# Transformer block with three mixing branches, gated convolutional feed-forward, final norm

A Trainium2 kernel in Tile, and a series of changes to it. Each change is traced through the code, then its result is given.

The kernel streams 150 weight pieces from HBM into `raw` tiles, splits each into a float32r high and low part, and forms every projection from three matmul passes over the split operands. Work that is not a projection, such as the local attention, the memory attention, the retention branch and the norms, is registered with `at(p, fn)` and issued by `tick()` after piece `p`, so it interleaves with the projections. PSUM is divided into tags `mm` (3 banks), `sps` (2), `tps` (2) and `yps` (1), and short-lived SBUF results share eight `w2` slots; a slot passes on when the last reader of its tile is done. The three branch outputs are gated and merged, projected, added to the input as `hT`, and passed through a gated convolutional feed-forward. The last stage transposes `hT` into the five `groups` tiles with `start` set on each first transpose, accumulates the `down` products on top, and normalises each token row into `hN` before the output DMAs.

## The inputs

The reference program's inputs, by name, type and shape:

~~~text
x: float32 [1, 256, 1024]
mem: float32 [1, 256, 1024]
g_mix: float32 [1, 1024]
w_in: float32 [1, 1024, 7168]
rel_bias: float32 [32, 8]
ret_gn_gain: float32 [1, 512]
g_mem: float32 [1, 1024]
w_mem_kv: float32 [1, 1024, 1024]
w_br_attn: float32 [1, 512, 1024]
w_br_ret: float32 [1, 512, 1024]
w_br_mem: float32 [1, 512, 1024]
w_out: float32 [1, 1024, 1024]
g_ffn: float32 [1, 1024]
w_up: float32 [1, 1024, 5632]
conv_w: float32 [1, 3, 5632]
conv_b: float32 [1, 5632]
w_down: float32 [1, 2816, 1024]
g_final: float32 [1024]
~~~

## The kernel

This version passes the check below.

~~~python
from collections import defaultdict
from contextlib import ExitStack
import numpy as np
import concourse.bass as bass
import concourse.tile as tile
from concourse import mybir
from concourse._compat import with_exitstack
FT = mybir.dt.float32
FR = mybir.dt.float32r
AF = mybir.ActivationFunctionType
OP = mybir.AluOpType
AX = mybir.AxisListType
P = 128
D = 1024
T = 256
KD = D // P
DFF = 2816
NF = DFF // P
EPS = 1e-6
NEG = -1e30
G_MEM, G_FFN, CONV_W, CONV_B = 0, 8, 16, 16 + 3 * 2 * NF
NPAR = CONV_B + 2 * NF
C_ID, C_COS, C_SIN, C_DEC, C_QIN, C_KOUT = 0, 128, 384, 640, 1152, 1664
NCONST = 1668
NREL = 384
NQ = 150
LA = 3
WARM = 16
PASSES = ((0, 0), (0, 1), (1, 0))
DEFER = 4
LAST = 3
@with_exitstack
def block_kernel(ctx, tc, w, xt, mt, xr, mr, par, cst, onehot, relb, gng, gfin, out):
    nc = tc.nc
    pool = lambda name, **k: ctx.enter_context(tc.tile_pool(name=name, bufs=1, **k))
    consts = pool("consts")
    rawp = pool("raw")
    wsp = pool("wsplit")
    act = pool("act")
    psp = pool("ps", space=bass.MemoryType.PSUM)
    dram = pool("dram", space=bass.MemoryType.DRAM)
    mixes = ExitStack()
    mix = mixes.enter_context(tc.tile_pool(name="mix", bufs=1))
    ctx.enter_context(tc.manual_schedule())
    def mm_ps():
        return psp.tile([P, 512], FT, name="mm", bufs=3)
    def s_ps():
        return psp.tile([P, 512], FT, name="sps", bufs=2)
    def t_ps():
        return psp.tile([P, 512], FT, name="tps", bufs=2)
    def y_ps():
        return psp.tile([P, 512], FT, name="yps", bufs=1)
    def raw8():
        return rawp.tile([P, 2048], FT, name="raw", bufs=4)
    def big8():
        return act.tile([P, 8 + 2048], FT, name="big8", bufs=2)
    def act16():
        return act.tile([P, 2, KD, T], FR, name="act16", bufs=2)
    def w2():
        return act.tile([P, 512], FT, name="w2", bufs=8)
    def qk_tile():
        return mix.tile([P, 4, T], FT, name="qk", bufs=2)
    def v_tile():
        return mix.tile([P, 2, 512], FT, name="vv", bufs=3)
    def yt_tile():
        return mix.tile([P, 2, 4, T], FR, name="yt", bufs=4)
    def kt(a):
        return a.rearrange("p (k t) -> p k t", t=T)
    def kt2(a):
        return a.rearrange("p (t d) -> p t d", d=D)
    def heads(a):
        return a.rearrange("p (h c) -> p h c", c=P)
    def bc2(a):
        return a[:, None, :].to_broadcast([P, 2, T])
    works = defaultdict(list)
    def at(p, fn, *args):
        works[p].append((fn, args))
    def tick():
        for fn, args in works.pop(count["used"] - 1, ()):
            fn(*args)
    raws, pieces = [], []
    count = {"used": 0}
    def load_ahead(n):
        while len(raws) < min(n, NQ // 2):
            raws.append(raw8())
            nc.sync.dma_start(raws[-1], w[len(raws) - 1])
    def piece_tiles():
        pieces.append((wsp.tile([P, 1024], FR, name="whi", bufs=4),
                       wsp.tile([P, 1024], FR, name="wlo", bufs=4)))
    def split_cols(q, a, b):
        hi, lo = pieces[q]
        r = raws[q // 2][:, 1024 * (q % 2) + a:1024 * (q % 2) + b]
        nc.scalar.copy(hi[:, a:b], r)
        nc.vector.tensor_tensor(out=lo[:, a:b], in0=r, in1=hi[:, a:b].bitcast(FT), op=OP.subtract)
    def piece():
        while len(pieces) < min(NQ, count["used"] + 1 + LA):
            q = len(pieces)
            load_ahead(q // 2 + 3)
            piece_tiles()
            split_cols(q, 0, 1024)
        count["used"] += 1
        return pieces[count["used"] - 1]
    def split_to(dst, s, src):
        nc.scalar.copy(dst[:, 0, s], src)
        nc.vector.tensor_tensor(out=dst[:, 1, s], in0=src, in1=dst[:, 0, s].bitcast(FT), op=OP.subtract)
    def proj_b(src, evac):
        ps = [mm_ps(), mm_ps()]
        for i in range(4):
            hi, lo = piece()
            for kk in range(2):
                k = 2 * i + kk
                wh, wl = hi[:, 512 * kk:512 * kk + 512], lo[:, 512 * kk:512 * kk + 512]
                for t in range(2):
                    xh, xl = src[:, 0, k, P * t:P * t + P], src[:, 1, k, P * t:P * t + P]
                    nc.tensor.matmul(ps[t], xh, wh, start=(k == 0), stop=False)
                    nc.tensor.matmul(ps[t], xl, wh, start=False, stop=False)
                    nc.tensor.matmul(ps[t], xh, wl, start=False, stop=(k == KD - 1))
            tick()
        for t in range(2):
            evac(t, ps[t])
    def unit(p, hi, lo, o, step, src, nk):
        order = [(k, a, b) for k in range(nk - 2) for a, b in PASSES]
        order += [(k, a, 0) for k in (nk - 2, nk - 1) for a in (0, 1)] + [(k, 0, 1) for k in (nk - 2, nk - 1)]
        for i, (k, a, b) in enumerate(order):
            wk = (hi, lo)[a][:, o + step * k:o + step * k + P]
            nc.tensor.matmul(p, wk, src[:, b, k], start=(i == 0), stop=(i == len(order) - 1))
    def proj_a(src, banks=1):
        ps = [mm_ps() for b in range(banks)]
        for f in range(2):
            hi, lo = piece()
            unit(ps[f % banks][:, T * f:T * f + T], hi, lo, 0, P, src, KD)
            tick()
        return kt(ps[0]) if banks == 1 else [kt(p)[:, f] for f, p in enumerate(ps)]
    def rsqrt(dst, ss, n, scale):
        v = act.tile([P, 2], FT, name="rs", bufs=3)
        nc.vector.tensor_scalar(v[:, :n], ss, scale, EPS, op0=OP.mult, op1=OP.add)
        nc.gpsimd.tensor_tensor(out=dst, in0=v[:, :n], in1=mhalf[:, :n], op=OP.pow)
    def gained(dst, k, src, g):
        nc.scalar.activation(dst[:, 0, k], src, AF.Copy, scale=g)
        nc.vector.scalar_tensor_tensor(dst[:, 1, k], src, g, dst[:, 0, k].bitcast(FT), op0=OP.mult, op1=OP.subtract)
    class Norm:
        def __init__(self, name, src, g, acc=None):
            self.src, self.g, self.acc = src, g, acc
            self.name = name
            self.col = consts.tile([P, 2], FT, name=name + "r")
            self.row = consts.tile([P, T], FT, name="nrow", bufs=2)
            self.out, self.tm = None, {}
        def squares(self, tok):
            self.ss = consts.tile([P, 2], FT, name=self.name + "s")
            for t in range(2):
                v = tok[:, D * t:D * t + D]
                nc.scalar.activation(v, v, AF.Square, accum_out=self.ss[:, t:t + 1])
        def factor_col(self):
            if self.acc is None:
                rsqrt(self.col, self.ss, 2, 1.0 / D)
                return
            ps = t_ps()
            for t in range(2):
                nc.tensor.matmul(ps[:, t:t + 1], self.acc[:, 0, P * t:P * t + P], one, start=True, stop=True)
            rsqrt(self.col, ps[:, 0:2], 2, 1.0 / D)
        def factor_row(self):
            ps = t_ps()
            for t in range(2):
                nc.tensor.transpose(ps[:, P * t:P * t + P], self.col[:, t:t + 1].to_broadcast([P, P]), ident)
            nc.vector.tensor_copy(self.row, ps[:, :T])
        def scaled(self, i):
            self.tm[i] = kt(w2())
            nc.gpsimd.tensor_tensor(out=self.tm[i], in0=self.src[:, 2 * i:2 * i + 2], in1=bc2(self.row), op=OP.mult)
        def split(self, i):
            if i == 0:
                self.out = act16()
            tm = self.tm.pop(i)
            for f in range(2):
                k = 2 * i + f
                gained(self.out, k, tm[:, f], self.g[:, k:k + 1])
        def set(self, col, row, scaled, split):
            at(col, self.factor_col)
            at(row, self.factor_row)
            for i in range(4):
                at(scaled, self.scaled, i)
                at(split + i, self.split, i)
    xs = big8()
    xf = kt(xs[:, 8:])
    for i in range(2):
        raws.append(raw8())
    w0, w1 = raws
    nc.scalar.dma_start(xs[:, :8 + T], xt[:, :8 + T])
    for a in (0, 512):
        nc.sync.dma_start(w0[:, a:a + 512], w[0, :, a:a + 512])
    nc.sync.dma_start(xs[:, 8 + T:8 + 2 * T], xt[:, 8 + T:8 + 2 * T])
    nc.sync.dma_start(w0[:, 1024:], w[0, :, 1024:])
    for i in range(2):
        a = 8 + 2 * T * (i + 1)
        nc.sync.dma_start(xs[:, a:a + 2 * T], xt[:, a:a + 2 * T])
        nc.sync.dma_start(w1[:, 1024 * i:1024 * i + 1024], w[1, :, 1024 * i:1024 * i + 1024])
    nc.sync.dma_start(xs[:, 8 + 6 * T:], xt[:, 8 + 6 * T:])
    load_ahead(3)
    ct = consts.tile([P, NCONST], FT, name="ct")
    ident = ct[:, C_ID:C_ID + P]
    nc.sync.dma_start(ct[:, :P], cst[:, :P])
    load_ahead(4)
    def token_rows(src):
        tok = raw8()
        nc.sync.dma_start(kt2(tok), src.rearrange("(t p) d -> p t d", p=P))
        return tok
    xtok = token_rows(xr)
    pr = consts.tile([P, NPAR], FT, name="pr")
    nc.sync.dma_start(pr, par)
    mhalf = consts.tile([P, 2], FT, name="mhalf")
    nc.vector.memset(mhalf, -0.5)
    one = consts.tile([P, 1], FT, name="one")
    nc.vector.memset(one, 1.0)
    zero = consts.tile([P, T], FR, name="zero")
    nc.vector.tensor_scalar(zero, mhalf[:, 0:1].to_broadcast([P, T]), 0.0, None, op0=OP.mult)
    nc.scalar.activation(act.tile([P, 2], FT, name="rs", bufs=3), mhalf, AF.Copy)
    wps = t_ps()
    for i in range(WARM):
        nc.tensor.matmul(wps[:, :T], zero[:, :P], zero, start=True, stop=True)
    xg = act16()
    nx = Norm("nx", xf, xs)
    def gain_x(k):
        gained(xg, k, xf[:, k], xs[:, k:k + 1])
    for k in range(LA):
        gain_x(k)
        piece_tiles()
        for a in (0, 512) if k == 0 else (0,):
            split_cols(k, a, a + (512 if k == 0 else 1024))
    def plain_v(dst):
        return lambda t, ps: nc.scalar.copy(dst[:, t], ps)
    vr, gr = v_tile(), v_tile()
    first = [(vr, 0, mm_ps()), (vr, 1, mm_ps()), (gr, 0, mm_ps()), (gr, 1, s_ps())]
    at(4, nx.squares, xtok)
    nx.set(6, 7, 7, 9)
    for k in range(KD):
        if k + LA < KD:
            gain_x(k + LA)
        hi, lo = piece()
        for g in (first[:2], first[2:]) if k < KD - 1 else [[b] for b in first]:
            for a, b in PASSES:
                for dst, t, ps in g:
                    o = 0 if dst is vr else 512
                    nc.tensor.matmul(ps, xg[:, b, k, P * t:P * t + P], (hi, lo)[a][:, o:o + 512],
                                     start=(k == 0 and a == b), stop=(k == KD - 1 and a == 1))
        tick()
    for dst, t, ps in first:
        nc.scalar.copy(dst[:, t], ps)
    ms = big8()
    mf = kt(ms[:, 8:])
    nm = Norm("nm", mf, pr[:, G_MEM:G_MEM + KD])
    def load_mem():
        nc.sync.dma_start(ms[:, 8:], mt)
        at(count["used"] + 2, nm.squares, token_rows(mr))
    at(9, load_mem)
    nm.set(15, 16, 16, 18)
    rb_sb = consts.tile([32, 8], FT, name="rb_sb")
    nc.sync.dma_start(rb_sb, relb)
    oh_sb = w2()[:32, :NREL]
    nc.sync.dma_start(oh_sb, onehot)
    hank = mix.tile([P, 8, 384], FT, name="hank", bufs=1)
    rel_d = dram.tile([8, NREL], FT, name="rel_d")
    tb = w2()[:8, :NREL]
    def rel_bias():
        ps = t_ps()
        nc.tensor.matmul(ps[:8, :NREL], rb_sb, oh_sb, start=True, stop=True)
        nc.vector.tensor_copy(tb, ps[:8, :NREL])
        nc.vector.memset(tb[:, :127], NEG)
    def rel_skew():
        base = rel_d[0:1, 0:1]
        for c0, n in ((0, 128), (128, 256)):
            nc.sync.dma_start(hank[:, :, c0:c0 + n],
                              bass.AP(tensor=base.tensor, offset=base.offset,
                                      ap=[[1, P], [NREL, 8], [1, n]]))
    at(9, rel_bias)
    at(11, nc.sync.dma_start, rel_d, tb)
    at(13, nc.sync.dma_start, ct[:, P:], cst[:, P:])
    at(12, rel_skew)
    qa, ka, va = qk_tile(), qk_tile(), v_tile()
    for dst in (qa, ka):
        for u in range(2):
            def late(d=dst[:, 2 * u:2 * u + 2], ps=proj_a(xg)):
                nc.vector.tensor_tensor(out=d, in0=ps, in1=bc2(nx.row), op=OP.mult)
            at(count["used"], late)
    xn = nx.out
    proj_b(xn, plain_v(va))
    ya = yt_tile()
    asc = 64 ** -0.5
    mo = {}
    halves = ((1, slice(0, 256)), (0, slice(256, 384)))
    def moba_s(i):
        mo["s"] = sps = [s_ps(), s_ps(), t_ps(), t_ps()]
        for f in range(2):
            for q, k, o in ((slice(128, 256), 256, 0), (slice(0, 128), 128, 256)):
                for hh in range(2):
                    pp = slice(64 * hh, 64 * hh + 64)
                    nc.tensor.matmul(sps[2 * f + hh][:, o:o + k], qa[pp, 2 * i + f, q], ka[pp, 2 * i + f, :k],
                                     start=True, stop=True)
    def moba_b(h):
        sp, sb = mo["s"][h % 4], w2()
        nc.vector.scalar_tensor_tensor(sb[:, :384], sp[:, :384], asc, hank[:, h, ::-1], op0=OP.mult, op1=OP.add)
        mx = act.tile([P, 2], FT, name="amx", bufs=4)
        for t, s in halves:
            nc.vector.tensor_reduce(out=mx[:, t:t + 1], in_=sb[:, s], axis=AX.X, op=OP.max, negate=True)
        mo["p", h] = sb, mx
    def moba_e(h):
        sb, mx = mo["p", h]
        sm = act.tile([P, 2], FT, name="asm", bufs=2)
        for t, s in halves:
            nc.scalar.activation(sb[:, s], sb[:, s], AF.Exp, bias=mx[:, t:t + 1], accum_out=sm[:, t:t + 1])
        mo["p", h] = sb, sm
    def moba_n(h):
        sb, sm = mo["p", h]
        ri = act.tile([P, 2], FT, name="ari", bufs=2)
        nc.vector.reciprocal(ri, sm)
        for t, s in halves:
            nc.vector.tensor_scalar(sb[:, s], sb[:, s], ri[:, t:t + 1], None, op0=OP.mult)
    def moba_t(h):
        sb, tp, pt = mo.pop(("p", h))[0], t_ps(), w2()
        nc.tensor.transpose(tp[:, 0:128], sb[:, 256:384], ident)
        nc.tensor.transpose(tp[:, 128:256], sb[:, 0:128], ident)
        nc.tensor.transpose(tp[:, 256:384], sb[:, 128:256], ident)
        nc.scalar.copy(pt[:, :384], tp[:, :384])
        mo["t", h] = pt
    def moba_v(i):
        mo["y"] = y_ps()
        for f in range(2):
            o = T * f
            for j, a in enumerate((0, 128)):
                for hh in range(2):
                    h = 4 * i + 2 * f + hh
                    src = mo["t", h][:, 0:256] if j == 0 else mo["t", h][:, 256:384]
                    nc.tensor.matmul(mo["y"][64 * hh:64 * hh + 64, o + a:o + 256], va[:, j, 64 * h:64 * h + 64],
                                     src, start=(j == 0), stop=(j == 1))
    def moba_y(i):
        split_to(ya, slice(2 * i, 2 * i + 2), kt(mo["y"]))
    for i in range(2):
        b = 20 + 8 * i
        at(b, moba_s, i)
        at(b + 8, moba_v, i)
        at(b + 9, moba_y, i)
        for j in range(4):
            at(b + 4 + j, moba_t, 4 * i + j)
            at(b + 2 + j, moba_n, 4 * i + j)
            at(b + 1 + j, moba_e, 4 * i + j)
            at(b + j, moba_b, 4 * i + j)
    qm, km = yt_tile(), yt_tile()
    vm = act.tile([P, 8 + 2048], FR, name="big8", bufs=2)[:, 8:].rearrange("p (a m f) -> p a m f", a=2, m=2)
    for u in range(2):
        split_to(qm, slice(2 * u, 2 * u + 2), proj_a(xn))
    for u in range(2):
        split_to(km, slice(2 * u, 2 * u + 2), proj_a(nm.out))
    proj_b(nm.out, lambda t, ps: split_to(vm, t, ps))
    ym = yt_tile()
    msc = 128 ** -0.5
    me = {}
    def mem_s(h):
        sp, pm = s_ps(), kt(w2())
        for t in range(2):
            for i, (a, b) in enumerate(PASSES):
                nc.tensor.matmul(sp[:, T * t:T * t + T], qm[:, a, h, P * t:P * t + P], km[:, b, h],
                                 start=(i == 0), stop=(i == 2))
        mx, neg = [act.tile([P, 2], FT, name=n, bufs=2) for n in ("mmx", "mnm")]
        nc.vector.tensor_reduce(out=mx[:, :, None], in_=kt(sp), axis=AX.X, op=OP.max)
        nc.vector.tensor_scalar(neg, mx, -msc, None, op0=OP.mult)
        me["p", h] = pm, sp, neg
    def mem_e(h):
        pm, sp, neg = me["p", h]
        sm = act.tile([P, 2], FT, name="msm", bufs=2)
        for t in range(2):
            nc.scalar.activation(pm[:, t], sp[:, T * t:T * t + T], AF.Exp, bias=neg[:, t:t + 1],
                                 scale=msc, accum_out=sm[:, t:t + 1])
        me["p", h] = pm, sm
    def mem_n(h):
        pm, sm = me["p", h]
        ri = act.tile([P, 2], FT, name="mri", bufs=2)
        nc.vector.reciprocal(ri, sm)
        for t in range(2):
            nc.vector.tensor_scalar(pm[:, t], pm[:, t], ri[:, t:t + 1], None, op0=OP.mult)
    def mem_t(h):
        pm, tp = me.pop(("p", h))[0], t_ps()
        pt = act.tile([P, 2, 512], FR, name="pt", bufs=1)
        for m in range(2):
            for t in range(2):
                nc.tensor.transpose(tp[:, T * m + P * t:T * m + P * t + P], pm[:, t, P * m:P * m + P], ident)
        split_to(pt, slice(0, 512), tp)
        me["t", h] = pt
    def mem_v(h):
        if h % 2 == 0:
            me["y"] = y_ps()
        o = T * (h % 2)
        for m in range(2):
            for i, (a, b) in enumerate(PASSES):
                nc.tensor.matmul(me["y"][:, o:o + T], vm[:, a, m, P * h:P * h + P], me["t", h][:, b, T * m:T * m + T],
                                 start=(m == 0 and i == 0), stop=(m == 1 and i == 2))
    def mem_y(i):
        split_to(ym, slice(2 * i, 2 * i + 2), kt(me["y"]))
    for h in range(4):
        b = 34 + 3 * h
        at(b + 4, mem_v, h)
        if h % 2 == 1:
            at(b + 5, mem_y, h // 2)
        at(b + 3, mem_t, h)
        at(b + 2, mem_n, h)
        at(b + 1, mem_e, h)
        at(b, mem_s, h)
    cos, sin = ct[:, C_COS:C_COS + T], ct[:, C_SIN:C_SIN + T]
    gnb = mix.tile([P, 8, 384], FT, name="hank", bufs=1).rearrange("p h c -> p (h c)")[:, :512]
    at(34, nc.sync.dma_start, gnb, bass.AP(tensor=gng.tensor, offset=gng.offset, ap=[[0, P], [1, 512]]))
    qr, kr = qk_tile(), qk_tile()
    for dst in (qr, kr):
        for u in range(2):
            ps = proj_a(xn)
            d, tmp = dst[:, 2 * u:2 * u + 2], kt(w2())
            nc.vector.tensor_tensor(out=d, in0=ps, in1=bc2(cos), op=OP.mult)
            for a, b in ((0, 64), (64, 0)):
                nc.vector.tensor_tensor(out=tmp[a:a + 64], in0=ps[b:b + 64],
                                        in1=sin[b:b + 64, None, :].to_broadcast([64, 2, T]), op=OP.mult)
            nc.gpsimd.tensor_tensor(out=d, in0=d, in1=tmp, op=OP.add)
    yr = yt_tile()
    dec = ct[:, C_DEC:C_DEC + 512]
    qin = ct[:, C_QIN:C_QIN + 512]
    re = {}
    def ret_k():
        re["k"] = act.tile([P, 4], FT, name="rk", bufs=1)
        nc.vector.tensor_scalar(re["k"], ct[:, C_KOUT:C_KOUT + 4], nx.col[:, 0:1], None, op0=OP.mult)
    def ret_x():
        sp, sd = s_ps(), w2()
        for h in range(4):
            nc.tensor.matmul(sp[:, P * h:P * h + P], kr[:, h, 0:P], qr[:, h, P:T], start=True, stop=True)
        for h in range(4):
            o = slice(P * h, P * h + P)
            nc.vector.scalar_tensor_tensor(sd[:, o], sp[:, o], re["k"][:, h:h + 1], qin[:, o], op0=OP.mult, op1=OP.mult)
        re["x"] = heads(sd)
    def ret_gate(t):
        re["g", t] = w2()
        nc.scalar.activation(re["g", t], gr[:, t], AF.Sigmoid, scale=nx.col[:, t:t + 1])
    def ret_gain(t):
        nc.vector.scalar_tensor_tensor(gr[:, t], gr[:, t], nx.col[:, t:t + 1], re.pop(("g", t)), op0=OP.mult, op1=OP.mult)
        nc.gpsimd.tensor_tensor(out=gr[:, t], in0=gr[:, t], in1=gnb, op=OP.mult)
    def ret_s(n):
        sp, c = s_ps(), slice(P * n, P * n + P)
        for h in range(4):
            nc.tensor.matmul(sp[:, P * h:P * h + P], kr[:, h, c], qr[:, h, c], start=True, stop=True)
        sd = w2()
        nc.vector.scalar_tensor_tensor(sd, sp, nx.col[:, n:n + 1], dec, op0=OP.mult, op1=OP.mult)
        re["sd", n] = heads(sd)
    def ret_y(n):
        yp, sd = y_ps(), re.pop(("sd", n))
        for h in range(4):
            o = slice(P * h, P * h + P)
            nc.tensor.matmul(yp[:, o], sd[:, h], vr[:, n, o], start=True, stop=(n == 0))
            if n == 1:
                nc.tensor.matmul(yp[:, o], re["x"][:, h], vr[:, 0, o], start=False, stop=True)
        bs = act.tile([P, 4, 6], FT, name="bs", bufs=1)
        mv = act.tile([P, 4, 2], FT, name="mv", bufs=1)
        rg = act.tile([P, 4], FT, name="rg", bufs=1)
        for h in range(4):
            nc.vector.bn_stats(bs[:, h], yp[:, P * h:P * h + P])
            nc.vector.bn_aggr(mv[:, h], bs[:, h])
        for i in range(2):
            rsqrt(rg[:, 2 * i:2 * i + 2], mv[:, 2 * i:2 * i + 2, 1], 2, 1.0)
        re["y", n] = yp, mv, rg
    def ret_n(n):
        yp, mv, rg = re.pop(("y", n))
        yn = heads(w2())
        for h in range(4):
            nc.vector.tensor_scalar(yn[:, h], yp[:, P * h:P * h + P], mv[:, h, 0:1], rg[:, h:h + 1],
                                    op0=OP.subtract, op1=OP.mult)
        nc.vector.tensor_mul(yn, yn, heads(gr[:, n]))
        re["n", n] = yn
    def ret_t(n):
        yn = re.pop(("n", n))
        if n == 0:
            re["t"] = [t_ps(), t_ps()]
        for h in range(4):
            o = T * (h % 2) + P * n
            nc.tensor.transpose(re["t"][h // 2][:, o:o + P], yn[:, h], ident)
    def ret_split(i):
        split_to(yr, slice(2 * i, 2 * i + 2), kt(re["t"][i]))
    for p, fn, *args in ((41, ret_k), (43, ret_gate, 0), (44, ret_gain, 0), (45, ret_s, 0),
                         (46, ret_gate, 1), (46, ret_y, 0), (47, ret_gain, 1), (48, ret_n, 0), (49, ret_s, 1), (50, ret_x),
                         (51, ret_t, 0), (51, ret_y, 1), (53, ret_n, 1), (55, ret_t, 1),
                         (56, ret_split, 0), (57, ret_split, 1)):
        at(p + 3, fn, *args)
    x2 = {}
    def load_x():
        x2["x"] = kt(raw8())
        nc.sync.dma_start(x2["x"], xt[:, 8:].rearrange("p (k t) -> p k t", t=T))
    at(70, load_x)
    mrg = kt(big8()[:, 8:])
    for bi, y in enumerate((ya, ym, yr)):
        for fp in range(4):
            z = proj_a(xn)
            hi, lo = piece()
            sg = kt(w2())
            nc.scalar.activation(sg, z, AF.Sigmoid)
            last = (bi, fp) == (2, 3)
            bps = [mm_ps() for f in range(1 + last)]
            for f in range(2):
                unit(bps[f * last][:, T * f:T * f + T], hi, lo, P * f, T, y, 4)
            bp = kt(bps[0])
            tick()
            m = mrg[:, 2 * fp:2 * fp + 2]
            if bi == 0:
                nc.vector.tensor_tensor(out=m, in0=bp, in1=sg, op=OP.mult)
            elif bi == 1:
                tm = kt(w2())
                nc.vector.tensor_tensor(out=tm, in0=bp, in1=sg, op=OP.mult)
                nc.gpsimd.tensor_tensor(out=m, in0=m, in1=tm, op=OP.add)
            else:
                if fp == 0:
                    mh = act16()
                tms = [w2()[:, :T] for f in range(2)]
                for f in range(2):
                    nc.vector.tensor_tensor(out=tms[f], in0=kt(bps[f * last])[:, f], in1=sg[:, f], op=OP.mult)
                    nc.vector.tensor_tensor(out=tms[f], in0=m[:, f], in1=tms[f], op=OP.add)
                for f in range(2):
                    split_to(mh, 2 * fp + f, tms[f])
    hg = act16()
    hT = kt(big8()[:, 8:])
    mixes.close()
    ffn = pool("ffn")
    nh = Norm("nh", hT, pr[:, G_FFN:G_FFN + KD], kt(w2()))
    for u in range(4):
        ps = proj_a(mh, 2)
        s = slice(2 * u, 2 * u + 2)
        for k in (2 * u, 2 * u + 1):
            nc.vector.tensor_tensor(out=hT[:, k], in0=ps[k % 2], in1=x2["x"][:, k], op=OP.add)
        for k in (2 * u, 2 * u + 1):
            gained(hg, k, hT[:, k], nh.g[:, k:k + 1])
        sq = nh.acc if u == 0 else kt(w2())
        nc.scalar.activation(sq, hT[:, s], AF.Square)
        if u:
            nc.vector.tensor_tensor(out=nh.acc, in0=nh.acc, in1=sq, op=OP.add)
        if u == 3:
            nc.vector.tensor_tensor(out=nh.acc[:, 0], in0=nh.acc[:, 0], in1=nh.acc[:, 1], op=OP.add)
    hN = ffn.tile([P, 2, D], FT, name="hN")
    groups = {}
    def residual():
        groups[0] = [(0, 512, t_ps()), (512, 1024, t_ps())]
        groups[1] = [(0, 512, s_ps()), (512, 768, y_ps()), (768, 1024, s_ps())]
        for t in range(2):
            for a, b, ps in groups[t]:
                for c in range(a, b, P):
                    nc.tensor.matmul(ps[:, c - a:c - a + P], hT[:, c // P, P * t:P * t + P], ident,
                                     is_transpose=True, start=(c == a), stop=False)
    U0 = 84
    nh.set(U0 + 1, U0 + 2, U0 + 2, U0 + 3)
    at(U0 + 43, residual)
    gfb = ffn.tile([P, D], FT, name="gfb")
    nc.sync.dma_start(gfb, bass.AP(tensor=gfin.tensor, offset=gfin.offset, ap=[[0, P], [1, D]]))
    ah = ffn.tile([P, 2, NF, T], FR, name="ah")
    acs = {}
    def cw(i, f):
        return pr[:, CONV_W + i * 2 * NF + f:CONV_W + i * 2 * NF + f + 1]
    def conv(f, ps):
        acs[f] = ac = kt(w2())
        for i in range(2):
            c = f + NF * i
            nc.scalar.activation(ac[:, i], ps[:, i], AF.Identity, bias=pr[:, CONV_B + c:CONV_B + c + 1],
                                 scale=cw(2, c))
        for s in (1, 2):
            for i in range(2):
                c = f + NF * i
                nc.vector.scalar_tensor_tensor(ac[:, i, s:], ps[:, i, :T - s], cw(2 - s, c), ac[:, i, s:],
                                               op0=OP.mult, op1=OP.add)
    def gate(f):
        ac = acs[f]
        nc.scalar.activation(ac[:, 0], ac[:, 0], AF.Gelu)
        nc.vector.tensor_mul(ac[:, 0], ac[:, 0], ac[:, 1])
    def keep(f):
        split_to(ah, f, acs.pop(f)[:, 0])
    for f in range(NF):
        ps = proj_a(hg if f < DEFER else nh.out)
        p = count["used"]
        if f < DEFER:
            def late(ps=ps, f=f, us=kt(w2())):
                nc.vector.tensor_tensor(out=us, in0=ps, in1=bc2(nh.row), op=OP.mult)
                at(U0 + 7 + 10 * f, conv, f, us)
            at(p, late)
            p = U0 + 7 + 10 * f
        else:
            conv(f, ps)
        at(p + 1, gate, f)
        at(p + 2, keep, f)
    def down(f, hi, lo, t, a, b, ps):
        xh, xl = ah[:, 0, f, P * t:P * t + P], ah[:, 1, f, P * t:P * t + P]
        p = ps[:, :b - a]
        nc.tensor.matmul(p, xh, hi[:, a:b], start=False, stop=False)
        nc.tensor.matmul(p, xl, hi[:, a:b], start=False, stop=False)
        nc.tensor.matmul(p, xh, lo[:, a:b], start=False, stop=(f == NF - 1))
    for f in range(NF - LAST):
        hi, lo = piece()
        for t in range(2):
            for g in groups[t]:
                down(f, hi, lo, t, *g)
        tick()
    ws = [piece() for _ in range(LAST)]
    assert not works, (list(works), count)
    outv = out.rearrange("(t p) d -> p t d", p=P)
    ros, sums = [], [[], []]
    def finish_sum(t, i):
        for j in range(LAST):
            down(NF - LAST + j, *ws[j], t, *groups[t][i])
    def square(t, i):
        a, b, ps = groups[t][i]
        ss = act.tile([P, 1], FT, name="oss", bufs=4)
        nc.scalar.activation(w2()[:, :b - a], ps[:, :b - a], AF.Square, accum_out=ss)
        v = act.tile([P, 1], FT, name="osv", bufs=4)
        nc.vector.tensor_scalar(v, ss, 1.0 / D, sums[t][i - 1] if i else EPS, op0=OP.mult, op1=OP.add)
        sums[t].append(v)
    def gain(t, i):
        a, b, ps = groups[t][i]
        nc.vector.tensor_tensor(out=hN[:, t, a:b], in0=ps[:, :b - a], in1=gfb[:, a:b], op=OP.mult)
    def factor(t):
        ros.append(act.tile([P, 1], FT, name="ro", bufs=2))
        nc.gpsimd.tensor_tensor(out=ros[t], in0=sums[t][-1], in1=mhalf[:, :1], op=OP.pow)
    def finish(t, done):
        if done < D:
            a, b, ps = groups[t][-1]
            nc.vector.scalar_tensor_tensor(hN[:, t, a:b], ps[:, :b - a], ros[t], gfb[:, a:b], op0=OP.mult, op1=OP.mult)
        nc.vector.tensor_scalar(hN[:, t, 512:done], hN[:, t, 512:done], ros[t], None, op0=OP.mult)
        nc.scalar.activation(hN[:, t, :512], hN[:, t, :512], AF.Copy, scale=ros[t])
        nc.sync.dma_start(outv[:, t, 512:], hN[:, t, 512:])
        nc.scalar.dma_start(outv[:, t, :512], hN[:, t, :512])
    for i in range(2):
        finish_sum(0, i)
        square(0, i)
        gain(0, i)
    factor(0)
    finish_sum(1, 0)
    finish(0, D)
    square(1, 0)
    gain(1, 0)
    finish_sum(1, 1)
    square(1, 1)
    gain(1, 1)
    finish_sum(1, 2)
    square(1, 2)
    factor(1)
    finish(1, 768)
def _constants():
    f = np.float32
    c = np.zeros((P, NCONST), f)
    c[:, C_ID:C_ID + P] = np.eye(P, dtype=f)
    half = 64
    inv = np.power(f(10000.0), -np.arange(half, dtype=f) / f(half)).astype(f)
    ang = (np.arange(T, dtype=f)[:, None] * inv).astype(f)
    cos, sin = np.cos(ang).astype(f).T, np.sin(ang).astype(f).T
    c[:half, C_COS:C_COS + T] = cos
    c[half:, C_COS:C_COS + T] = cos
    c[:half, C_SIN:C_SIN + T] = sin
    c[half:, C_SIN:C_SIN + T] = -sin
    lg = np.log1p(-np.power(2.0, -5.0 - np.arange(4)))
    i = np.arange(P)
    d = i[None, :] - i[:, None]
    ks = 128 ** -0.5
    for h in range(4):
        c[:, C_DEC + P * h:C_DEC + P * h + P] = np.where(d >= 0, np.exp(lg[h] * np.maximum(d, 0)), 0.0) * ks
        c[:, C_QIN + P * h:C_QIN + P * h + P] = np.exp(lg[h] * (i + 1.0))[None, :]
        c[:, C_KOUT + h] = np.exp(lg[h] * (P - 1.0 - i)) * ks
    dist = np.arange(NREL) - 127
    df = np.maximum(dist, 1).astype(f)
    large = 16 + (np.log(df / f(16)) / f(np.log(2048 / 16)) * f(16)).astype(np.int32)
    b = np.where(dist < 16, np.maximum(dist, 0), np.minimum(large, 31))
    onehot = (np.arange(32)[:, None] == b[None, :]).astype(f)
    return c, onehot
def _weights(i):
    q = []
    def cols(w, c0, n, step=128):
        for c in range(c0, c0 + n, step):
            b = w[:, c:c + step]
            q.append(b.reshape(-1, P, step).transpose(1, 0, 2).reshape(P, 1024))
    def rows(w, c0):
        for r in range(0, D, 256):
            q.append(w[r:r + 256, c0:c0 + 512].reshape(2, P, 512).transpose(1, 0, 2).reshape(P, 1024))
    wi, kv = i["w_in"][0], i["w_mem_kv"][0]
    for r in range(0, D, P):
        q.append(wi[r:r + P, 2560:3584])
    cols(wi, 0, 512)
    cols(wi, 512, 512)
    rows(wi, 1024)
    cols(wi, 3584, 512)
    cols(kv, 0, 512)
    rows(kv, 512)
    cols(wi, 1536, 512)
    cols(wi, 2048, 512)
    for z, name in ((4096, "w_br_attn"), (6144, "w_br_mem"), (5120, "w_br_ret")):
        for fp in range(4):
            cols(wi, z + 256 * fp, 256)
            cols(i[name][0], 256 * fp, 256, 256)
    cols(i["w_out"][0], 0, D)
    up = i["w_up"][0]
    for f in range(NF):
        cols(up, P * f, P)
        cols(up, DFF + P * f, P)
    dn = i["w_down"][0]
    for f in range(NF):
        q.append(dn[P * f:P * f + P])
    a = np.empty((len(q) // 2, P, 2048), np.float32)
    for j, b in enumerate(q):
        a[j // 2, :, 1024 * (j % 2):1024 * (j % 2) + 1024] = b
    return a
def _perpart(v):
    return np.asarray(v).reshape(-1, P).T
def kernel(**inputs):
    import concourse.bacc as _bacc
    from concourse.bass_utils import run_bass_kernel_spmd as _run
    i = {k: np.asarray(v) for k, v in inputs.items()}
    cst, onehot = _constants()
    cw = i["conv_w"][0]
    par = np.concatenate([_perpart(i["g_mem"][0]), _perpart(i["g_ffn"][0]),
                          _perpart(cw[0]), _perpart(cw[1]), _perpart(cw[2]), _perpart(i["conv_b"][0])], axis=1)
    tr = lambda a: np.ascontiguousarray(a.T.reshape(KD, P, T).transpose(1, 0, 2))
    arrays = {
        "w": _weights(i),
        "xt": np.concatenate([_perpart(i["g_mix"][0]), tr(i["x"][0]).reshape(P, KD * T)], axis=1),
        "mt": tr(i["mem"][0]).reshape(P, KD * T),
        "xr": i["x"][0], "mr": i["mem"][0],
        "par": par, "cst": cst, "onehot": onehot, "relb": i["rel_bias"],
        "gng": i["ret_gn_gain"][0], "gfin": i["g_final"],
    }
    arrays = {k: np.ascontiguousarray(v) for k, v in arrays.items()}
    nc = _bacc.Bacc("TRN2", target_bir_lowering=False, num_devices=1)
    args = {k: nc.dram_tensor(f"in_{k}", a.shape, mybir.dt.from_np(a.dtype), kind="ExternalInput").ap()
            for k, a in arrays.items()}
    args["out"] = nc.dram_tensor("out_dram", (T, D), FT, kind="ExternalOutput").ap()
    with tile.TileContext(nc) as tc:
        block_kernel(tc, **args)
    r = _run(nc, [{f"in_{k}": a for k, a in arrays.items()}], core_ids=[0])
    return r.results[0]["out_dram"].reshape(1, T, D)
~~~

## The check

Each version is built for the chip and then run in the instruction-level simulator with its race detector on. The run must end, and the outputs must be finite and agree with the reference within bounds. A version can fail by a data race (a PSUM bank conflict among them), a semaphore race, a deadlock, NaN or inf, wrong values, a read of memory that it has not written, or a refusal by the build. The simulator fills memory that was never written with NaN and refuses most reads of bytes that still belong to an earlier tile. Tile gives a tile its slot at its first write; tiles of one tag take their slots in the order in which the code first writes them, while other ready work may be reordered; a deadlock over slots is found when the kernel is built.

## Change 1, to the kernel above

~~~diff
--- before.py
+++ after.py
@@ -432,9 +432,9 @@
         re["x"] = heads(sd)
     def ret_gate(t):
         re["g", t] = w2()
-        nc.scalar.activation(re["g", t], gr[:, t], AF.Sigmoid, scale=nx.col[:, t:t + 1])
+        nc.scalar.activation(re["g", t], gr[:, t], AF.Sigmoid)
     def ret_gain(t):
-        nc.vector.scalar_tensor_tensor(gr[:, t], gr[:, t], nx.col[:, t:t + 1], re.pop(("g", t)), op0=OP.mult, op1=OP.mult)
+        nc.vector.tensor_mul(gr[:, t], gr[:, t], re.pop(("g", t)))
         nc.gpsimd.tensor_tensor(out=gr[:, t], in0=gr[:, t], in1=gnb, op=OP.mult)
     def ret_s(n):
         sp, c = s_ps(), slice(P * n, P * n + P)
@@ -534,18 +534,15 @@
         if u == 3:
             nc.vector.tensor_tensor(out=nh.acc[:, 0], in0=nh.acc[:, 0], in1=nh.acc[:, 1], op=OP.add)
     hN = ffn.tile([P, 2, D], FT, name="hN")
-    groups = {}
-    def residual():
-        groups[0] = [(0, 512, t_ps()), (512, 1024, t_ps())]
-        groups[1] = [(0, 512, s_ps()), (512, 768, y_ps()), (768, 1024, s_ps())]
-        for t in range(2):
-            for a, b, ps in groups[t]:
-                for c in range(a, b, P):
-                    nc.tensor.matmul(ps[:, c - a:c - a + P], hT[:, c // P, P * t:P * t + P], ident,
-                                     is_transpose=True, start=(c == a), stop=False)
+    def token_major(t, hf):
+        tp = t_ps()
+        for j in range(4):
+            nc.tensor.transpose(tp[:, P * j:P * j + P], hT[:, 4 * hf + j, P * t:P * t + P], ident)
+        nc.scalar.copy(hN[:, t, 512 * hf:512 * hf + 512], tp)
     U0 = 84
     nh.set(U0 + 1, U0 + 2, U0 + 2, U0 + 3)
-    at(U0 + 43, residual)
+    for i in range(4):
+        at(U0 + 20 + 4 * i, token_major, i // 2, i % 2)
     gfb = ffn.tile([P, D], FT, name="gfb")
     nc.sync.dma_start(gfb, bass.AP(tensor=gfin.tensor, offset=gfin.offset, ap=[[0, P], [1, D]]))
     ah = ffn.tile([P, 2, NF, T], FR, name="ah")
@@ -582,6 +579,8 @@
             conv(f, ps)
         at(p + 1, gate, f)
         at(p + 2, keep, f)
+    groups = [[(0, 512, t_ps()), (512, 1024, t_ps())],
+              [(0, 512, s_ps()), (512, 768, y_ps()), (768, 1024, s_ps())]]
     def down(f, hi, lo, t, a, b, ps):
         xh, xl = ah[:, 0, f, P * t:P * t + P], ah[:, 1, f, P * t:P * t + P]
         p = ps[:, :b - a]
~~~

The change drops the `nx.col` scale from `ret_gate` and `ret_gain`, and replaces the `residual` transposes into `groups` with `token_major` copies into `hN`. Two things are to be checked: whether `gr` already carries the per-token factor of `nx` when `ret_gate` and `ret_gain` read it, and whether the sums that `down` builds in `groups` start from defined contents and the output includes the residual `hT`.

`gr` is one of the destinations in `first`: matmuls over `xg`, then `nc.scalar.copy(dst[:, t], ps)`. `xg` comes from `gained(xg, k, xf[:, k], xs[:, k:k + 1])`, which applies the gain only. The per-token factor lives in `nx.col`, so neither the sigmoid nor the product now sees it. That fault alters values and stops no instruction.

The `groups` tiles are now created after the FFN loop, and the first instruction on them is in `down` for `f == 0`: `nc.tensor.matmul(p, xh, hi[:, a:b], start=False, stop=False)`. The Trainium skill's page "PSUM — Partial Sum Buffer" states that a matmul without `first_mm` adds wherever the written bit is set. `groups[0][0]` takes one of two `tps` banks, last used by tiles such as those of `token_major` at ticks 104 to 116, whose fp32 transposes set the bits.

This matmul therefore reads bytes of an earlier `tps` tile and is refused. `gain` and `finish` also overwrite the residual in `hN`, but values are compared only after a completed run.

Verdict: it reads memory that it has not written, or goes out of bounds.

Result: the version read memory that it had not written, or went out of bounds.

~~~text
RuntimeError: Attempt to read data for psum tensor tps_4772 (id: 121) accessed memory that's potentially conflicting with
  - tps_4214 (line 50, id: 112)
~~~

## Change 2, to the kernel above

~~~diff
--- before.py
+++ after.py
@@ -338,7 +338,7 @@
         at(b + 8, moba_v, i)
         at(b + 9, moba_y, i)
         for j in range(4):
-            at(b + 4 + j, moba_t, 4 * i + j)
+            at(b + 5 + j // 2 * 2, moba_t, 4 * i + j)
             at(b + 2 + j, moba_n, 4 * i + j)
             at(b + 1 + j, moba_e, 4 * i + j)
             at(b + j, moba_b, 4 * i + j)
@@ -476,8 +476,8 @@
             nc.tensor.transpose(re["t"][h // 2][:, o:o + P], yn[:, h], ident)
     def ret_split(i):
         split_to(yr, slice(2 * i, 2 * i + 2), kt(re["t"][i]))
-    for p, fn, *args in ((41, ret_k), (43, ret_gate, 0), (44, ret_gain, 0), (45, ret_s, 0),
-                         (46, ret_gate, 1), (46, ret_y, 0), (47, ret_gain, 1), (48, ret_n, 0), (49, ret_s, 1), (50, ret_x),
+    for p, fn, *args in ((41, ret_k), (43, ret_gate, 0), (44, ret_gain, 0), (45, ret_s, 0), (45, ret_s, 1),
+                         (46, ret_gate, 1), (46, ret_y, 0), (46, ret_x), (47, ret_gain, 1), (48, ret_n, 0),
                          (51, ret_t, 0), (51, ret_y, 1), (53, ret_n, 1), (55, ret_t, 1),
                          (56, ret_split, 0), (57, ret_split, 1)):
         at(p + 3, fn, *args)
@@ -594,10 +594,11 @@
             for g in groups[t]:
                 down(f, hi, lo, t, *g)
         tick()
+    nc.scalar.activation(act.tile([P, 2], FT, name="rs", bufs=3), mhalf, AF.Sqrt, scale=-1.0)
     ws = [piece() for _ in range(LAST)]
     assert not works, (list(works), count)
     outv = out.rearrange("(t p) d -> p t d", p=P)
-    ros, sums = [], [[], []]
+    sums = [], []
     def finish_sum(t, i):
         for j in range(LAST):
             down(NF - LAST + j, *ws[j], t, *groups[t][i])
@@ -606,38 +607,34 @@
         ss = act.tile([P, 1], FT, name="oss", bufs=4)
         nc.scalar.activation(w2()[:, :b - a], ps[:, :b - a], AF.Square, accum_out=ss)
         v = act.tile([P, 1], FT, name="osv", bufs=4)
-        nc.vector.tensor_scalar(v, ss, 1.0 / D, sums[t][i - 1] if i else EPS, op0=OP.mult, op1=OP.add)
+        if b < D:
+            nc.vector.tensor_scalar(v, ss, 1.0 / D, sums[t][i - 1] if i else EPS, op0=OP.mult, op1=OP.add)
+        else:
+            nc.scalar.activation(v, ss, AF.Sqrt, bias=sums[t][i - 1], scale=1.0 / D)
         sums[t].append(v)
     def gain(t, i):
         a, b, ps = groups[t][i]
         nc.vector.tensor_tensor(out=hN[:, t, a:b], in0=ps[:, :b - a], in1=gfb[:, a:b], op=OP.mult)
-    def factor(t):
-        ros.append(act.tile([P, 1], FT, name="ro", bufs=2))
-        nc.gpsimd.tensor_tensor(out=ros[t], in0=sums[t][-1], in1=mhalf[:, :1], op=OP.pow)
-    def finish(t, done):
-        if done < D:
-            a, b, ps = groups[t][-1]
-            nc.vector.scalar_tensor_tensor(hN[:, t, a:b], ps[:, :b - a], ros[t], gfb[:, a:b], op0=OP.mult, op1=OP.mult)
-        nc.vector.tensor_scalar(hN[:, t, 512:done], hN[:, t, 512:done], ros[t], None, op0=OP.mult)
-        nc.scalar.activation(hN[:, t, :512], hN[:, t, :512], AF.Copy, scale=ros[t])
-        nc.sync.dma_start(outv[:, t, 512:], hN[:, t, 512:])
+    def finish(t):
+        ro = act.tile([P, 1], FT, name="ro", bufs=2)
+        nc.vector.reciprocal(ro, sums[t][-1])
+        a, b, ps = groups[t][-1]
+        nc.vector.scalar_tensor_tensor(hN[:, t, a:b], ps[:, :b - a], ro, gfb[:, a:b], op0=OP.mult, op1=OP.mult)
+        nc.sync.dma_start(outv[:, t, a:b], hN[:, t, a:b])
+        nc.scalar.activation(hN[:, t, :512], hN[:, t, :512], AF.Copy, scale=ro)
         nc.scalar.dma_start(outv[:, t, :512], hN[:, t, :512])
-    for i in range(2):
-        finish_sum(0, i)
-        square(0, i)
-        gain(0, i)
-    factor(0)
-    finish_sum(1, 0)
-    finish(0, D)
-    square(1, 0)
-    gain(1, 0)
-    finish_sum(1, 1)
-    square(1, 1)
-    gain(1, 1)
-    finish_sum(1, 2)
-    square(1, 2)
-    factor(1)
-    finish(1, 768)
+        if a > 512:
+            nc.vector.tensor_scalar(hN[:, t, 512:a], hN[:, t, 512:a], ro, None, op0=OP.mult)
+            nc.sync.dma_start(outv[:, t, 512:a], hN[:, t, 512:a])
+    for t in range(2):
+        for i in range(len(groups[t])):
+            finish_sum(t, i)
+            if (t, i) == (1, 0):
+                finish(0)
+            square(t, i)
+            if groups[t][i][1] < D:
+                gain(t, i)
+    finish(1)
 def _constants():
     f = np.float32
     c = np.zeros((P, NCONST), f)
~~~

The change reschedules `moba_t`, `ret_s` and `ret_x`, and computes the final norm factor with a ScalarE `Sqrt` and a VectorE `reciprocal`, in a reordered tail. Two things are to be checked: whether every `w2`, `sps` and `tps` slot is freed by work coming before the write that needs it, and whether `finish` scales every column of `hN` exactly once by the inverse root of mean square plus `EPS`.

With `b` 20 or 28, `moba_b` reads the `tps` tiles of `moba_s` at b + 2 and b + 3. `moba_t` runs at b + 5 and b + 7, after `moba_n(1)` at b + 3 and `moba_n(3)` at b + 5, and its own copy empties each `tps` tile. Four `sb` tiles become four `pt` tiles, read by `moba_v` at b + 8; with `pm` and `tmp` that is six of eight `w2` slots. `ret_s(0)` and `ret_s(1)` at 48 follow `mem_e(3)` at 44, the last `sps` reader before them. Their `scalar_tensor_tensor` frees both banks for `ret_x` at 49, and `ret_y(0)` at 49 and `ret_y(1)` at 54 consume the results. From 48 to 54 at most four `w2` tiles are live, `sg` included.

For `b < D`, `square` adds ss/D to the previous sum, starting from `EPS`; for `b == D` it takes `Sqrt` of the complete sum, and `ro` is its reciprocal. At t = 0, `Copy` scales columns 0–511 and `scalar_tensor_tensor` 512–1023. At t = 1 the parts are 0–511, 512–767 and 768–1023. `gain` skips the last group, so every column meets `gfb` and `ro` once.

Verdict: it passes the check.

Result: the version passed the check.

## Change 3, on top of change 2

This one passes the check and is taken as given; a later change starts from it.

~~~diff
--- before.py
+++ after.py
@@ -594,7 +594,6 @@
             for g in groups[t]:
                 down(f, hi, lo, t, *g)
         tick()
-    nc.scalar.activation(act.tile([P, 2], FT, name="rs", bufs=3), mhalf, AF.Sqrt, scale=-1.0)
     ws = [piece() for _ in range(LAST)]
     assert not works, (list(works), count)
     outv = out.rearrange("(t p) d -> p t d", p=P)
~~~

## Change 4, on top of change 2

~~~diff
--- before.py
+++ after.py
@@ -30,7 +30,7 @@
 DEFER = 4
 LAST = 3
 @with_exitstack
-def block_kernel(ctx, tc, w, xt, mt, xr, mr, par, cst, onehot, relb, gng, gfin, out):
+def block_kernel(ctx, tc, w, xt, mt, xr, mr, par, cst, relb, gng, gfin, out):
     nc = tc.nc
     pool = lambda name, **k: ctx.enter_context(tc.tile_pool(name=name, bufs=1, **k))
     consts = pool("consts")
@@ -252,18 +252,16 @@
         at(count["used"] + 2, nm.squares, token_rows(mr))
     at(9, load_mem)
     nm.set(15, 16, 16, 18)
-    rb_sb = consts.tile([32, 8], FT, name="rb_sb")
+    rb_sb = consts.tile([8, 32], FT, name="rb_sb")
     nc.sync.dma_start(rb_sb, relb)
-    oh_sb = w2()[:32, :NREL]
-    nc.sync.dma_start(oh_sb, onehot)
     hank = mix.tile([P, 8, 384], FT, name="hank", bufs=1)
     rel_d = dram.tile([8, NREL], FT, name="rel_d")
     tb = w2()[:8, :NREL]
     def rel_bias():
-        ps = t_ps()
-        nc.tensor.matmul(ps[:8, :NREL], rb_sb, oh_sb, start=True, stop=True)
-        nc.vector.tensor_copy(tb, ps[:8, :NREL])
-        nc.vector.memset(tb[:, :127], NEG)
+        nc.gpsimd.memset(tb[:, :127], NEG)
+        for b, a, n in _bucket_runs():
+            src = rb_sb[:, b:b + n] if n == 16 and b == 0 else rb_sb[:, b:b + 1].to_broadcast([8, n])
+            nc.gpsimd.tensor_copy(tb[:, 127 + a:127 + a + n], src)
     def rel_skew():
         base = rel_d[0:1, 0:1]
         for c0, n in ((0, 128), (128, 256)):
@@ -655,12 +653,13 @@
         c[:, C_DEC + P * h:C_DEC + P * h + P] = np.where(d >= 0, np.exp(lg[h] * np.maximum(d, 0)), 0.0) * ks
         c[:, C_QIN + P * h:C_QIN + P * h + P] = np.exp(lg[h] * (i + 1.0))[None, :]
         c[:, C_KOUT + h] = np.exp(lg[h] * (P - 1.0 - i)) * ks
-    dist = np.arange(NREL) - 127
-    df = np.maximum(dist, 1).astype(f)
-    large = 16 + (np.log(df / f(16)) / f(np.log(2048 / 16)) * f(16)).astype(np.int32)
-    b = np.where(dist < 16, np.maximum(dist, 0), np.minimum(large, 31))
-    onehot = (np.arange(32)[:, None] == b[None, :]).astype(f)
-    return c, onehot
+    return c
+def _bucket_runs():
+    f = np.float32
+    d = np.arange(16, T)
+    b = 16 + (np.log(d.astype(f) / f(16)) / f(np.log(2048 / 16)) * f(16)).astype(np.int32)
+    b = np.minimum(b, 31)
+    return [(0, 0, 16)] + [(int(k), int(d[b == k][0]), int((b == k).sum())) for k in np.unique(b)]
 def _weights(i):
     q = []
     def cols(w, c0, n, step=128):
@@ -703,7 +702,7 @@
     import concourse.bacc as _bacc
     from concourse.bass_utils import run_bass_kernel_spmd as _run
     i = {k: np.asarray(v) for k, v in inputs.items()}
-    cst, onehot = _constants()
+    cst = _constants()
     cw = i["conv_w"][0]
     par = np.concatenate([_perpart(i["g_mem"][0]), _perpart(i["g_ffn"][0]),
                           _perpart(cw[0]), _perpart(cw[1]), _perpart(cw[2]), _perpart(i["conv_b"][0])], axis=1)
@@ -713,7 +712,7 @@
         "xt": np.concatenate([_perpart(i["g_mix"][0]), tr(i["x"][0]).reshape(P, KD * T)], axis=1),
         "mt": tr(i["mem"][0]).reshape(P, KD * T),
         "xr": i["x"][0], "mr": i["mem"][0],
-        "par": par, "cst": cst, "onehot": onehot, "relb": i["rel_bias"],
+        "par": par, "cst": cst, "relb": i["rel_bias"].T,
         "gng": i["ret_gn_gain"][0], "gfin": i["g_final"],
     }
     arrays = {k: np.ascontiguousarray(v) for k, v in arrays.items()}
~~~

The change builds the relative-bias table `tb` with GpSimd memset and copies from a transposed `rb_sb`, driven by `_bucket_runs`, instead of a one-hot matmul. Two things are to be checked: whether every column of `tb` that the copy to `rel_d` reads has been written, and whether the runs give each distance that `rel_skew` fetches the same bucket as the one-hot table did.

`tb` is `w2()[:8, :NREL]`, 384 columns wide, and `at(11, nc.sync.dma_start, rel_d, tb)` reads all of them. At tick 9 `rel_bias` writes columns 0 to 126 with the memset, and run `(0, 0, 16)` writes 127 to 142. The remaining runs come from `d = np.arange(16, T)`, distances 16 to 255, which land in columns 143 to 382. The writes cover 127 + 16 + 240 = 383 columns. Column 383, distance 256, is left unwritten on all eight partitions, so the copy to `rel_d` reads memory without contents and is refused.

The buckets themselves agree. Distances 0 to 15 take `rb_sb[:, 0:16]` in order, and distances 16 to 255 use the same float32 logarithm clipped at 31, each run broadcasting column `b` of the transposed table. `rel_skew` starts both blocks at `base.offset` and reaches offset 127 + 255 = 382 in a row. A chip would copy stale bytes into column 383 and use them nowhere; only the simulator's rule on unwritten memory is broken.

Verdict: it reads memory that it has not written, or goes out of bounds.

Result: the version read memory that it had not written, or went out of bounds.

~~~text
RuntimeError: Attempt to read data for sbuf tensor w2_329 (id: 60) accessed memory that's partially uninitialized
~~~

## Change 5, on top of change 3

~~~diff
--- before.py
+++ after.py
@@ -338,7 +338,7 @@
         at(b + 8, moba_v, i)
         at(b + 9, moba_y, i)
         for j in range(4):
-            at(b + 5 + j // 2 * 2, moba_t, 4 * i + j)
+            at(b + 4 + j, moba_t, 4 * i + j)
             at(b + 2 + j, moba_n, 4 * i + j)
             at(b + 1 + j, moba_e, 4 * i + j)
             at(b + j, moba_b, 4 * i + j)
@@ -476,8 +476,8 @@
             nc.tensor.transpose(re["t"][h // 2][:, o:o + P], yn[:, h], ident)
     def ret_split(i):
         split_to(yr, slice(2 * i, 2 * i + 2), kt(re["t"][i]))
-    for p, fn, *args in ((41, ret_k), (43, ret_gate, 0), (44, ret_gain, 0), (45, ret_s, 0), (45, ret_s, 1),
-                         (46, ret_gate, 1), (46, ret_y, 0), (46, ret_x), (47, ret_gain, 1), (48, ret_n, 0),
+    for p, fn, *args in ((41, ret_k), (43, ret_gate, 0), (44, ret_gain, 0), (45, ret_s, 0),
+                         (46, ret_gate, 1), (46, ret_y, 0), (47, ret_gain, 1), (48, ret_n, 0), (49, ret_s, 1), (50, ret_x),
                          (51, ret_t, 0), (51, ret_y, 1), (53, ret_n, 1), (55, ret_t, 1),
                          (56, ret_split, 0), (57, ret_split, 1)):
         at(p + 3, fn, *args)
@@ -597,7 +597,7 @@
     ws = [piece() for _ in range(LAST)]
     assert not works, (list(works), count)
     outv = out.rearrange("(t p) d -> p t d", p=P)
-    sums = [], []
+    ros, sums = [], [[], []]
     def finish_sum(t, i):
         for j in range(LAST):
             down(NF - LAST + j, *ws[j], t, *groups[t][i])
@@ -606,10 +606,7 @@
         ss = act.tile([P, 1], FT, name="oss", bufs=4)
         nc.scalar.activation(w2()[:, :b - a], ps[:, :b - a], AF.Square, accum_out=ss)
         v = act.tile([P, 1], FT, name="osv", bufs=4)
-        if b < D:
-            nc.vector.tensor_scalar(v, ss, 1.0 / D, sums[t][i - 1] if i else EPS, op0=OP.mult, op1=OP.add)
-        else:
-            nc.scalar.activation(v, ss, AF.Sqrt, bias=sums[t][i - 1], scale=1.0 / D)
+        nc.vector.tensor_scalar(v, ss, 1.0 / D, sums[t][i - 1] if i else EPS, op0=OP.mult, op1=OP.add)
         sums[t].append(v)
     def gain(t, i):
         a, b, ps = groups[t][i]
~~~

The change restores the staggered schedule of `moba_t`, `ret_s` and `ret_x`, and makes `square` form every partial sum with the VectorE `tensor_scalar`. Two things are to be checked: whether the `w2`, `sps` and `tps` slots are freed in time under the restored order, and whether `ro` in `finish` is the inverse square root of mean square plus `EPS`, given what `sums[t][-1]` holds.

With `b` 20 or 28, `moba_t` for index j runs at b + 4 + j, two ticks after its `moba_n`. The `tps` tiles of `moba_s` were last read by `moba_b` at b + 2 and b + 3, so both banks are free by b + 4. Four `sb` tiles turn into four `pt` tiles, read by `moba_v` at b + 8. `ret_s(0)` runs at 48, `ret_s(1)` at 52 and `ret_x` at 53; each empties its `sps` tile with `scalar_tensor_tensor`, and `ret_y(1)` at 54 reads the last two results. The slots hold.

`square` now makes `sums[0][0]` equal to ss0/D + EPS and `sums[0][1]` equal to ss1/D plus that, so `sums[t][-1]` is m + EPS, with m the mean square of the row. `finish` runs `nc.vector.reciprocal(ro, sums[t][-1])`, giving 1/(m + EPS) instead of its square root. `ro` multiplies every column of both halves, so each of the 256 rows is divided by the root of m + EPS once too often. The rows are `hT` plus unnormalised `down` sums, so nothing holds m at 1, and the output is finite and wrong.

Verdict: it gives wrong values.

Result: the version gave wrong values.

~~~text
output 0 (1, 256, 1024): relative error 9.916e-01 (under 2e-2 is asked for); farthest at (0, 212, 586): 0.3111667037010193 for 39.039676666259766
~~~
